# A change to a kernel

A Trainium2 kernel in raw Bass. Each change is traced through the code before it is run; then its result is given, and at the end why.

## The inputs

From the reference program:

~~~python
D_MODEL = 1024
BATCH = 1
SEQ = 1024
DEPTH = 1
DEC_BATCH = 8
DEC_SEQ = 4
PAST_LEN = 1024
PAGE_SIZE = 128
HEAD_DIM = 64
N_HEADS_A = D_MODEL // HEAD_DIM
D_ATTN = N_HEADS_A * HEAD_DIM
DILATED_BRANCHES = ((128, 1), (512, 4), (2048, 16))
MAX_WINDOW = max(w for w, _ in DILATED_BRANCHES)
BLK = 128
ATTN_SCALE = HEAD_DIM ** -0.5
N_BUCKETS = 32
MAX_EXACT = N_BUCKETS // 2
MAX_DISTANCE = MAX_WINDOW
SSM_HEAD_DIM = 64
N_HEADS_S = D_MODEL // SSM_HEAD_DIM
D_SSM = N_HEADS_S * SSM_HEAD_DIM
SSM_GROUPS = 2
D_STATE = 128
CONV_WIDTH = 4
CONV_DIM = D_SSM + 2 * SSM_GROUPS * D_STATE
SSD_CHUNK = 128
D_MIX = D_ATTN + D_SSM
D_IN_PROJ = 3 * D_ATTN + D_SSM + CONV_DIM + N_HEADS_S
D_FF = 4 * D_MODEL
EPS = 1e-6
kernel_name = 'hymba_dilated_ssd_decoder_step'
_drawn_inputs = setup_inputs
def setup_inputs(seed: int = 0) -> dict:
    key = jax.random.key(seed)
    ks = jax.random.split(key, 24)
    nrm = jax.random.normal
    win_buf = min(MAX_WINDOW, PAST_LEN)
    def gain(k, n):
        return 1.0 + 0.05 * nrm(k, (DEPTH, n), jnp.float32)
    dt0 = jnp.exp(jax.random.uniform(ks[12], (DEPTH, N_HEADS_S), jnp.float32, math.log(1e-3), math.log(1e-1)))
    return {
        'x_prompt': nrm(ks[0], (BATCH, SEQ, D_MODEL), jnp.float32),
        'x_sample': nrm(ks[1], (DEC_BATCH, DEC_SEQ, D_MODEL), jnp.float32),
        'cache_attn_k': nrm(ks[2], (DEPTH, DEC_BATCH, win_buf, N_HEADS_A, HEAD_DIM), jnp.float32),
        'cache_attn_v': nrm(ks[3], (DEPTH, DEC_BATCH, win_buf, N_HEADS_A, HEAD_DIM), jnp.float32),
        'state_conv': nrm(ks[4], (DEPTH, DEC_BATCH, CONV_WIDTH - 1, CONV_DIM), jnp.float32),
        'state_ssm': 0.1 * nrm(ks[5], (DEPTH, DEC_BATCH, N_HEADS_S, SSM_HEAD_DIM, D_STATE), jnp.float32),
        'norm_mix': gain(ks[6], D_MODEL),
        'w_in': nrm(ks[7], (DEPTH, D_MODEL, D_IN_PROJ), jnp.float32) * D_MODEL ** -0.5,
        'q_norm': gain(ks[8], HEAD_DIM),
        'k_norm': gain(ks[9], HEAD_DIM),
        'rel_bias': 0.5 * nrm(ks[10], (N_BUCKETS, N_HEADS_A), jnp.float32),
        'conv_w': nrm(ks[11], (DEPTH, CONV_WIDTH, CONV_DIM), jnp.float32) * CONV_WIDTH ** -0.5,
        'conv_b': 0.01 * nrm(ks[13], (DEPTH, CONV_DIM), jnp.float32),
        'dt_bias': dt0 + jnp.log(-jnp.expm1(-dt0)),
        'a_log': jnp.log(jax.random.uniform(ks[14], (DEPTH, N_HEADS_S), jnp.float32, 1.0, 16.0)),
        'd_skip': 1.0 + 0.1 * nrm(ks[15], (DEPTH, N_HEADS_S), jnp.float32),
        'ssm_norm': gain(ks[16], D_SSM),
        'w_out': nrm(ks[17], (DEPTH, D_MIX, D_MODEL), jnp.float32) * D_MIX ** -0.5,
        'norm_ffn': gain(ks[18], D_MODEL),
        'w_up': nrm(ks[19], (DEPTH, D_MODEL, D_FF), jnp.float32) * D_MODEL ** -0.5,
        'w_down': nrm(ks[20], (DEPTH, D_FF, D_MODEL), jnp.float32) * D_FF ** -0.5,
    }
def setup_inputs(seed=0):
    import zlib
    import numpy as np
    out = dict(_drawn_inputs(seed))
    spreads = {}
    factors = {'q_norm': 8.0, 'conv_b': 2.808}
    for name, (base, spread) in spreads.items():
        noise = np.random.default_rng([zlib.crc32(name.encode()), seed]).standard_normal(out[name].shape)
        drawn = base * np.exp(spread * noise) if base else spread * noise
        out[name] = jnp.asarray(drawn.astype(out[name].dtype))
    for name, factor in factors.items():
        out[name] = (out[name] * factor).astype(out[name].dtype)
    return out
~~~

## The kernel

This version passes the check below. Parts that the changes do not touch are left out, as marked.

~~~python
import math
from contextlib import ExitStack, contextmanager
import numpy as np
import concourse.bass as bass
from concourse import mybir
from concourse.alu_op_type import AluOpType as ALU
ACT = mybir.ActivationFunctionType
F32 = mybir.dt.float32
F32R = mybir.dt.float32r
AX = mybir.AxisListType.X
P = 128
D = 1024
KD = D // P
SEQ = 1024
NT = SEQ // P
NB_DEC, T_DEC = 8, 4
NS = NB_DEC * T_DEC
NTOK = SEQ + NS
NPAD = SEQ + P
PAST = 1024
HD = 64
NH = D // HD
# ... lines 23 to 28 left out
QK_TILES, XBC_TILES, Z_TILES = 2 * KD, XBC // P, KD
START = 1
NEG = -1e30
BRANCHES = ((128, 1), (512, 4), (2048, 16))
NBUCKET = 32
LMAX = PAST + T_DEC - 1
LLEN = LMAX + P
FAR = P
DENSE = 512
NKEY = FAR + DENSE + T_DEC
VT = (FAR + DENSE) // P
NG = 3
TG = NTOK // NG
GROUPS = tuple((g * TG, TG) for g in range(NG))
FC = 512
FT = FC // P
# ... lines 45 to 81 left out
    count = sum(((dist >= 0) & (dist <= w) & (dist % d == 0)).astype(np.int32) for w, d in BRANCHES)
# ... lines 83 to 87 left out
        self.dram = dram
# ... lines 89 to 91 left out
        self.skewed = self.sems("bias_skewed")
    def sems(self, name, n=1):
        made = [(self.part_stack or self.stack).enter_context(self.nc.semaphore(f"{name}{i}")) for i in range(n)]
        if self.part_stack:
            self.part_sems += made
            self.unprimed += made
        return made if n > 1 else made[0]
# ... lines 99 to 109 left out
                def _(pool):
                    for sem in used:
                        pool.sem_clear(sem)
# ... lines 113 to 119 left out
    def c(self, start, width, rows=P):
        return self.const[0:rows, start:start + width]
def bank(acc, c, w):
    return acc[:, c // TG * 512:c // TG * 512 + w]
def in_banks(acc):
# ... lines 125 to 140 stand in the diff
        onehot = mem.enter_context(nc.sbuf_tensor("onehot", [NBUCKET + 1, LLEN], F32))
        bias = mem.enter_context(nc.sbuf_tensor("bias_aug", [NBUCKET + 1, NH], F32))
        table = mem.enter_context(nc.sbuf_tensor("table", [NH, LLEN], F32))
        acc = mem.enter_context(nc.psum_tensor("table_ps", [P, 3 * 512], F32))
        loaded, made, copied, stored = (kit.sems(f"dist_{n}") for n in ("loaded", "made", "copied", "stored"))
        ones_set = kit.sems("dist_ones")
        with nc.Block() as block:
            @block.gpsimd
            def _(pool):
                kit.prime(pool)
            @block.sync
            def _(sp):
                sp.dma_start(onehot[:], dram["onehot"]).then_inc(loaded, 16)
                sp.dma_start(bias[0:NBUCKET, :], dram["rel_bias"]).then_inc(loaded, 16)
# ... lines 155 to 171 stand in the diff
            @block.tensor
            def _(pe):
                pe.wait_ge(loaded, START + 32)
                pe.wait_ge(ones_set, START + 1)
                for c in range(0, LLEN, 512):
                    w = min(512, LLEN - c)
                    mm = pe.matmul(acc[0:NH, c:c + w], bias[:], onehot[:, c:c + w], start=True, stop=True)
                mm.then_inc(made, 1)
            @block.scalar
# ... lines 181 to 219 stand in the diff
            @block.tensor
            def _(pe):
                for k in range(KD):
                    pe.wait_ge(squared[k % 2], START + k // 2 + 1)
                    for c, w in GROUPS:
                        mm = pe.matmul(bank(acc, c, w), kit.c(C_ONES, P), sq[:, k % 2, c:c + w],
                                       start=(k == 0), stop=(k == KD - 1))
                    mm.then_inc(summed[k % 2], 1)
            @block.vector
# ... lines 229 to 241 stand in the diff
                dve.wait_ge(lo_made[(KD - 1) % 2], START + KD // 2)
def project(kit, x_hi, x_lo, gains):
    nc, dram = kit.nc, kit.dram
    NQ, NX, NZ = QK_TILES, XBC_TILES, Z_TILES
    with ExitStack() as mem:
        def sb(n, s, d=F32):
            return mem.enter_context(nc.sbuf_tensor(n, s, d))
        w_raw, w_hi, w_lo = sb("w_raw", [P, 2, D]), sb("w_hi", [P, 2, KD, P], F32R), sb("w_lo", [P, 2, KD, P], F32R)
        out = sb("proj_out", [P, 2, NTOK])
        raw, sq, rinv = sb("proj_raw", [P, 2, NTOK]), sb("proj_sq", [P, 2, NTOK]), sb("proj_rinv", [P, 2, NTOK])
# ... lines 252 to 257 left out
        gain = sb("qk_gain", [P, 2, 1])
        eps = sb("qk_eps", [P, 1])
        acc = [mem.enter_context(nc.psum_tensor(f"proj_ps{j}", [P, 3 * 512], F32)) for j in range(2)]
        ssq = [mem.enter_context(nc.psum_tensor(f"proj_ss{j}", [P, 512], F32)) for j in range(2)]
        w_loaded, w_hi_made, w_split = (kit.sems(f"w_{n}", 2) for n in ("loaded", "hi", "split"))
        made, freed = kit.sems("proj_made", 2), kit.sems("proj_freed", 2)
        squared = kit.sems("qk_squared", 2)
        summed, rooted = kit.sems("qk_summed", 2), kit.sems("qk_rooted", 2)
        inverted, normed = kit.sems("qk_inverted", 2), kit.sems("qk_normed", 2)
        gained = kit.sems("qk_gained", 2)
        stored = kit.sems("proj_stored", 2)
        small = kit.sems("proj_small")
# ... lines 270 to 275 left out
        with nc.Block() as block:
            @block.sync
            def _(sp):
                sp.dma_start(taps[:], dram["conv_taps"]).then_inc(small, 16)
                sp.dma_start(past_s[:], dram["conv_past"]).then_inc(small, 16)
                with sp.Fori(0, (NQ + NX + NZ) // 2) as i:
                    for j in range(2):
                        sp.wait_ge(w_split[j], START + i)
                        sp.dma_start(w_raw[:, j, :], dram["w_feat"][bass.ds(2 * i + j, 1)]
                                     .rearrange("o p c -> p (o c)")).then_inc(w_loaded[j], 16)
            @block.gpsimd
            def _(pool):
                kit.prime(pool)
                with pool.Fori(0, (NQ + NX + NZ) // 2) as i:
                    for j in range(2):
# ... lines 291 to 294 left out
                        pool.tensor_copy(w_hi[:, j], raw_w).then_inc(w_hi_made[j], 1)
                        pool.wait_ge(w_hi_made[j], START + i + 1)
                        pool.tensor_tensor(w_lo[:, j], raw_w, w_hi[:, j].bitcast(F32),
# ... lines 298 to 304 stand in the diff
                        for wt, xt in ((w_hi, x_hi), (w_hi, x_lo), (w_lo, x_hi)):
                            for c, w in GROUPS:
                                first = k == 0 and wt is w_hi and xt is x_hi
# ... lines 308 to 317 stand in the diff
                        else:
                            pe.wait_ge(rooted[1], START + 2 * n + j)
                        pe.matmul(ssq[s][:, 0:w], kit.c(C_HEADONE, P), sq[:, j, c:c + w],
# ... lines 321 to 355 stand in the diff
                        act.wait_ge(made[j], START + i + base + 1)
# ... lines 357 to 367 left out
                        act.sem_inc(freed[j], 1)
                        act.wait_ge(conv[j], START + (i + 1) * WIDTH)
                        act.activation(out[:, j, :], raw[:, j, :], ACT.Silu,
# ... lines 371 to 376 stand in the diff
                        act.wait_ge(made[j], START + i + zbase + 1)
                        act.wait_ge(stored[j], START + 16 * (i + zbase))
                        act.activation(grouped(out[:, j, :]), in_banks(acc[j]), ACT.Silu).then_inc(z_silu[j], 1)
# ... lines 380 to 439 left out
def project_tokens(kit, x_hi, x_lo):
    nc, dram = kit.nc, kit.dram
    NTT = NT + 1
    NV = D + NH
# ... lines 444 to 456 stand in the diff
            @block.sync
# ... lines 458 to 475 stand in the diff
                    j = t % 2
                    if t >= 2:
                        pe.wait_ge(v_copied[j], START + t // 2)
# ... lines 479 to 485 stand in the diff
                                w = min(TG, NV - c)
                                mm = pe.matmul(bank(acc[j], c, w), xt[:, k, tok], wt[:, k, c:c + w],
                                               start=(k == 0 and wt is w_hi and xt is x_hi),
                                               stop=(k == KD - 1 and xt is x_lo))
# ... lines 490 to 495 stand in the diff
                    if t >= 2:
                        act.wait_ge(stored[j], START + 16 * (t // 2))
# ... lines 498 to 511 left out
                for j in range(2):
# ... lines 513 to 518 stand in the diff
                    dve.wait_ge(v_copied[j], START + t // 2 + 1)
                    dve.tensor_tensor(dt_raw[:, t, :], bank(acc[j], D, TG)[:, D % TG:NV - D // TG * TG], bias[:],
# ... lines 521 to 529 left out
def attend_prompt(kit):
    nc, dram = kit.nc, kit.dram
# ... lines 532 to 535 left out
    for _, _, qt, _ in items:
        row = [(total + n, b0, min(4, qt + 1 - b0)) for n, b0 in enumerate(range(0, qt + 1, 4))]
# ... lines 538 to 544 stand in the diff
        q_raw, k_raw, v_raw = sb("att_q", [P, 2, 2, SEQ]), sb("att_k", [P, 2, 2, SEQ]), sb("att_v", [P, 2, NT, P])
# ... lines 546 to 548 left out
        bias = sb("att_bias", [P, 2, 2, SEQ])
# ... lines 550 to 552 left out
        oT = sb("att_oT", [P, 2, SEQ])
# ... lines 554 to 560 stand in the diff
        flipped, hi_kept, lo_kept = (kit.sems(f"att_{n}", 2) for n in ("flipped", "hi", "lo"))
# ... lines 562 to 568 left out
                yield tuple(k if 0 <= k < N else None for k in (n + first, n + second, n + third))
# ... lines 570 to 580 stand in the diff
                                sp.dma_start(q_raw[rows, jp, h, :], dram["qk"][bass.ds(pair * P + h * HD, HD), 0:SEQ]
# ... lines 582 to 591 stand in the diff
                with pool.Fori(0, NPAIR // 2) as i:
# ... lines 593 to 647 left out
            def _(dve):
                def bias_max(i, n):
# ... lines 650 to 656 stand in the diff
# ... lines 657 to 753 left out
def attend_sample(kit):
    nc, dram = kit.nc, kit.dram
    R = NH * T_DEC
    LAST = NB_DEC // 2 - 1
    VD = 2
    with ExitStack() as mem:
        def sb(n, s, d=F32):
            return mem.enter_context(nc.sbuf_tensor(n, s, d))
# ... lines 762 to 767 left out
        bias = sb("sa_bias", [R, NKEY])
# ... lines 769 to 781 left out
        inverted, normed = kit.sems("sa_inverted", 2), kit.sems("sa_normed", 2)
        flipped, hi_kept, lo_kept = (kit.sems(f"sa_{n}", 2) for n in ("flipped", "hi", "lo"))
        multiplied, owned, gathered, o_kept = (kit.sems(f"sa_{n}", 2) for n in
                                               ("multiplied", "owned", "gathered", "okept"))
        stored = kit.sems("sa_stored")
# ... lines 787 to 979 left out
    nc, dram = kit.nc, kit.dram
    HG = NH // 2
    with ExitStack() as mem:
        def sb(n, s, d=F32):
            return mem.enter_context(nc.sbuf_tensor(n, s, d))
# ... lines 985 to 995 left out
        loaded = kit.sems("ssd_loaded", 2)
# ... lines 997 to 1003 left out
        stored, state_stored = kit.sems("ssd_stored", 2), kit.sems("ssd_ststored")
# ... lines 1005 to 1017 left out
                def store(i, j):
                    sp.wait_ge(gated[j], START + i + 1)
                    sp.dma_start(dram["mix"][D:2 * D, bass.ds((2 * i + j) * P, P)].rearrange("(f p) t -> p f t", p=P),
                                 yT[:, j]).then_inc(stored[j], 16)
# ... lines 1022 to 1176 left out
            def _(pool):
                kit.prime(pool)
            @block.sync
            def _(sp):
                sp.dma_start(dram["ssm_p"], state[:]).then_inc(state_stored, 16)
                sp.wait_ge(state_stored, START + 16)
def scan_sample(kit, neg_a, skip):
    nc, dram = kit.nc, kit.dram
    with ExitStack() as mem:
        def sb(n, s, d=F32):
            return mem.enter_context(nc.sbuf_tensor(n, s, d))
# ... lines 1188 to 1200 left out
        loaded, state_loaded = kit.sems("ss_loaded"), kit.sems("ss_stloaded", 2)
# ... lines 1202 to 1208 left out
        y_turned, stored = kit.sems("ss_yturned"), kit.sems("ss_stored")
        def heads(ap):
            return ap.rearrange("p (h c) -> p h c", h=NH)
        def per_head(ap, rows, w=HD):
# ... lines 1213 to 1215 left out
            def _(pool):
                kit.prime(pool)
# ... lines 1218 to 1360 left out
def out_project(kit, h, gain):
    nc, dram = kit.nc, kit.dram
    KM = 2 * KD
    with ExitStack() as mem:
        def sb(n, s, d=F32):
# ... lines 1366 to 1379 stand in the diff
                def _(pool):
                    kit.prime(pool)
# ... lines 1382 to 1414 stand in the diff
                        g = k // (KD // 2)
                        pe.wait_ge(squared[k % 2], START + k // 2 + 1)
                        for c, w in GROUPS:
                            mm = pe.matmul(bank(acc[g], c, w), kit.c(C_ONES, P), sq[:, k % 2, c:c + w],
                                           start=(k % (KD // 2) == 0), stop=(k % (KD // 2) == KD // 2 - 1))
# ... lines 1420 to 1440 stand in the diff
            w_lo = tmp.enter_context(nc.sbuf_tensor("wo_lo", [P, 2, KM // 2, P], F32R))
            acc = [tmp.enter_context(nc.psum_tensor(f"wo_ps{g}", [P, 3 * 512], F32)) for g in range(2)]
            w_loaded, w_hi_made, w_split, w_used = (kit.sems(f"wo_{n}", 2) for n in ("loaded", "hi", "split", "used"))
            made, added, x_loaded = kit.sems("wo_made", 2), kit.sems("wo_added", 2), kit.sems("wo_x")
            with nc.Block() as block:
                @block.sync
                def _(sp):
                    sp.dma_start(h[:], dram["x"].rearrange("(f p) t -> p f t", p=P)).then_inc(x_loaded, 16)
                    with sp.Fori(0, KD) as i:
                        for s in range(2):
                            sp.wait_ge(w_split[s], START + i)
                            sp.dma_start(w_raw[:, s, :], dram["w_out"][bass.ds(i, 1), :, s * D:(s + 1) * D]
                                         .rearrange("o p c -> p (o c)")).then_inc(w_loaded[s], 16)
# ... lines 1454 to 1493 left out
def feed_forward(kit, h, x_hi, x_lo):
    nc, dram = kit.nc, kit.dram
    with ExitStack() as mem:
        def sb(n, s, d=F32):
            return mem.enter_context(nc.sbuf_tensor(n, s, d))
        w_raw, w_hi, w_lo = sb("wf_raw", [P, 2, D]), sb("wf_hi", [P, 2, KD, P], F32R), sb("wf_lo", [P, 2, KD, P], F32R)
        r_hi, r_lo = sb("r_hi", [P, FT, NTOK], F32R), sb("r_lo", [P, FT, NTOK], F32R)
        relu, r_sq = sb("relu", [P, 2, NTOK]), sb("r_sq", [P, 2, NTOK])
        acc = [mem.enter_context(nc.psum_tensor(f"ff_ps{j}", [P, 3 * 512], F32)) for j in range(2)]
        w_loaded, w_hi_made, w_split = (kit.sems(f"wf_{n}", 2) for n in ("loaded", "hi", "split"))
        w_used = kit.sems("wf_used", 2)
        up_made, relued, squared, hi_made, split = (kit.sems(f"ff_{n}", 2) for n in ("up", "relu", "sq", "hi", "split"))
        down_made, added = kit.sems("ff_down", 2), kit.sems("ff_added", 2)
        stored = kit.sems("ff_stored")
# ... lines 1508 to 1510 left out
            def _(sp):
                with sp.Fori(0, NFC) as i:
                    for n in range(2 * FT):
                        j = n % 2
                        sp.wait_ge(w_split[j], START + UN * i + n // 2)
                        src = dram["w_up"] if n < FT else dram["w_down"]
                        sp.dma_start(w_raw[:, j, :], src[bass.ds(FT * i + n % FT, 1)]
                                     .rearrange("o p c -> p (o c)")).then_inc(w_loaded[j], 16)
# ... lines 1519 to 1608 left out
            def _(pool):
                kit.prime(pool)
            @block.sync
            def _(sp):
                sp.dma_start(dram["y"].rearrange("(f p) t -> p f t", p=P), h[:]).then_inc(stored, 16)
                sp.wait_ge(stored, START + 16)
def prepare_parameters(kit, small, neg_a):
    nc, dram = kit.nc, kit.dram
    loaded, made = kit.sems("param_loaded"), kit.sems("param_made")
    with nc.Block() as block:
        @block.gpsimd
        def _(pool):
            kit.prime(pool)
        @block.sync
        def _(sp):
            sp.dma_start(small[:], dram["params"]).then_inc(loaded, 16)
            sp.dma_start(neg_a[:], dram["a_log"].partition_broadcast(P)).then_inc(loaded, 16)
        @block.scalar
        def _(act):
            act.wait_ge(loaded, START + 32)
            act.activation(neg_a[:], neg_a[:], ACT.Exp).then_inc(made, 1)
        @block.vector
        def _(dve):
            dve.wait_ge(made, START + 1)
            dve.tensor_scalar(neg_a[:], neg_a[:], -1.0, None, ALU.mult).then_inc(made, 1)
            dve.tensor_scalar(small[:, PAR_Q:PAR_Q + KD], small[:, PAR_Q:PAR_Q + KD], HD ** -0.5, None,
                              ALU.mult).then_inc(made, 1)
            dve.wait_ge(made, START + 3)
PAR_MIX, PAR_Q, PAR_K, PAR_FFN, PAR_SSM, PAR_SKIP = (KD * n for n in range(6))
PAR_END = 6 * KD
def build(nc, dram):
    with ExitStack() as stack:
        kit = Kit(nc, stack, dram)
        small = stack.enter_context(nc.sbuf_tensor("params", [P, PAR_END], F32))
# ... lines 1643 to 1657 stand in the diff
            attend_prompt(kit)
# ... lines 1659 to 1662 left out
        with kit.part(), ExitStack() as mem:
            h = mem.enter_context(nc.sbuf_tensor("h", [P, KD, NTOK], F32))
# ... lines 1665 to 1671 stand in the diff
    t = w.reshape(k // rows_of_tile, rows_of_tile, n // cols_of_tile, cols_of_tile)
# ... lines 1673 to 1679 left out
    w_tok = np.concatenate([v, dt], axis=1).reshape(KD, P, D + NH)
# ... lines 1681 to 1717 left out
    arrays, dram = {}, {}
    for name, a in lay_out(inputs).items():
        arrays[f"in_{name}"] = a
        dram[name] = nc.dram_tensor(f"in_{name}", a.shape, F32, kind="ExternalInput").ap()
    for name, shape in _OUTS.items():
        dram[name] = nc.dram_tensor(f"out_{name}", shape, F32, kind="ExternalOutput").ap()
    for name, shape in _SCRATCH.items():
        dram[name] = nc.dram_tensor(f"tmp_{name}", shape, F32).ap()
    build(nc, dram)
    r = run_bass_kernel_spmd(nc, [arrays], core_ids=[0]).results[0]
    y, qk, v, tail = r["out_y"], r["out_qk"], r["out_v"], r["out_conv_tail"]
# ... lines 1729 to 1743 left out
~~~

## The check

Each version is built for the chip and then run in the instruction-level simulator with its race detector on. The run must end, and the outputs must be finite and agree with the reference within bounds. A version can fail by a data race, a semaphore race, a deadlock, NaN or inf, wrong values, a read of memory that it has not written, or a refusal by the build. The simulator fills memory that was never written with NaN and refuses most reads of bytes that still belong to an earlier tile.

## Change 1, to the kernel above

~~~diff
--- before.py
+++ after.py
@@ -125,16 +125,23 @@
     return acc[:].rearrange("p (g c) -> p g c", g=NG)[:, :, 0:TG]
 def grouped(ap):
     return ap.rearrange("p (g c) -> p g c", g=NG)
-def load_constants(kit):
+def load_constants(kit, x, x_loaded):
     nc = kit.nc
+    primed = kit.sems("primed")
     with nc.Block() as block:
         @block.gpsimd
         def _(pool):
             kit.prime(pool)
+            pool.sem_inc(primed, 1)
         @block.sync
         def _(sp):
             sp.dma_start(kit.const[:], kit.dram["consts"]).then_inc(kit.const_loaded, 16)
             sp.wait_ge(kit.const_loaded, 16)
+        @block.scalar
+        def _(act):
+            act.wait_ge(primed, START + 1)
+            for k in range(KD):
+                act.dma_start(x[:, k, :], kit.dram["x"][k * P:(k + 1) * P, :]).then_inc(x_loaded[k], 16)
 def distance_table(kit):
     nc, dram = kit.nc, kit.dram
     with ExitStack() as mem:
@@ -155,17 +162,6 @@
                 sp.wait_ge(copied, START + 1)
                 sp.dma_start(dram["table"], table[:]).then_inc(stored, 16)
                 sp.wait_ge(stored, START + 16)
-                table_of, rows = dram["table"].tensor, dram["bias_rows"].rearrange("(h p) c -> h p c", h=NH)
-                sp.dma_start(rows, bass.AP(table_of, LMAX - (NT - 1) * P, [[LLEN, NH], [-1, P], [1, SEQ]])
-                             ).then_inc(kit.skewed, 16)
-                rows = dram["bias_sample"].rearrange("(h t) c -> h t c", h=NH)
-                for t in range(T_DEC):
-                    sp.dma_start(rows[:, t, 0:FAR].rearrange("h (g r) -> h g r", r=4),
-                                 bass.AP(table_of, LMAX - PAST - t, [[LLEN, NH], [16, FAR // 4], [1, 4]])
-                                 ).then_inc(kit.skewed, 16)
-                    sp.dma_start(rows[:, t, FAR:NKEY],
-                                 bass.AP(table_of, LMAX - DENSE - t, [[LLEN, NH], [1, DENSE + T_DEC]])
-                                 ).then_inc(kit.skewed, 16)
             @block.vector
             def _(dve):
                 dve.memset(bias[NBUCKET:NBUCKET + 1, :], 1.0).then_inc(ones_set, 1)
@@ -181,39 +177,49 @@
             def _(act):
                 act.wait_ge(made, START + 1)
                 act.activation(table[:], acc[0:NH, 0:LLEN], ACT.Copy).then_inc(copied, 1)
-def rms_split(kit, name, x, loads, gain, x_hi, x_lo):
+def skew_rows(kit, eng, heads):
+    dram = kit.dram
+    for head in heads:
+        eng.dma_start(dram["bias_rows"][head * P:(head + 1) * P, :],
+                      bass.AP(dram["table"].tensor, head * LLEN + LMAX - (NT - 1) * P, [[-1, P], [1, SEQ]])
+                      ).then_inc(kit.skewed, 16)
+def skew_sample(kit, eng):
+    dram = kit.dram
+    table_of, rows = dram["table"].tensor, dram["bias_sample"].rearrange("(h t) c -> h t c", h=NH)
+    for t in range(T_DEC):
+        eng.dma_start(rows[:, t, 0:FAR].rearrange("h (g r) -> h g r", r=4),
+                      bass.AP(table_of, LMAX - PAST - t, [[LLEN, NH], [16, FAR // 4], [1, 4]])
+                      ).then_inc(kit.skewed, 16)
+        eng.dma_start(rows[:, t, FAR:NKEY],
+                      bass.AP(table_of, LMAX - DENSE - t, [[LLEN, NH], [1, DENSE + T_DEC]])
+                      ).then_inc(kit.skewed, 16)
+def rms_split(kit, name, x, loaded, gain, x_hi, x_lo):
     nc = kit.nc
     with ExitStack() as mem:
         sq = mem.enter_context(nc.sbuf_tensor(f"{name}_sq", [P, 2, NTOK], F32))
-        rinv = mem.enter_context(nc.sbuf_tensor(f"{name}_rinv", [P, NTOK], F32))
+        rms = mem.enter_context(nc.sbuf_tensor(f"{name}_rms", [P, NTOK], F32))
         u = mem.enter_context(nc.sbuf_tensor(f"{name}_u", [P, 2, NTOK], F32))
         eps = mem.enter_context(nc.sbuf_tensor(f"{name}_eps", [P, 1], F32))
         acc = mem.enter_context(nc.psum_tensor(f"{name}_ps", [P, 3 * 512], F32))
-        loaded = kit.sems(f"{name}_loaded", KD)
         squared, summed = kit.sems(f"{name}_squared", 2), kit.sems(f"{name}_summed", 2)
-        rooted, inverted = kit.sems(f"{name}_rooted"), kit.sems(f"{name}_inverted")
+        rooted = kit.sems(f"{name}_rooted")
         scaled, hi_made, lo_made = (kit.sems(f"{name}_{n}", 2) for n in ("scaled", "hi", "lo"))
         eps_set = kit.sems(f"{name}_eps")
         with nc.Block() as block:
             @block.gpsimd
             def _(pool):
                 kit.prime(pool)
-            @block.sync
-            def _(sp):
-                for k, pairs in enumerate(loads):
-                    for dst, src in pairs:
-                        sp.dma_start(dst, src).then_inc(loaded[k], 16)
             @block.scalar
             def _(act):
                 for k in range(KD):
-                    if loads:
-                        act.wait_ge(loaded[k], START + 16 * len(loads[k]))
+                    if loaded:
+                        act.wait_ge(loaded[k], START + 16)
                     if k >= 2:
                         act.wait_ge(summed[k % 2], START + k // 2)
                     act.activation(sq[:, k % 2, :], x[:, k, :], ACT.Square).then_inc(squared[k % 2], 1)
                 act.wait_ge(summed[(KD - 1) % 2], START + KD // 2)
                 act.wait_ge(eps_set, START + 1)
-                act.activation(grouped(rinv[:]), in_banks(acc), ACT.Sqrt, bias=eps[:], scale=1.0 / D).then_inc(rooted, 1)
+                act.activation(grouped(rms[:]), in_banks(acc), ACT.Sqrt, bias=eps[:], scale=1.0 / D).then_inc(rooted, 1)
                 for k in range(KD):
                     act.wait_ge(scaled[k % 2], START + k // 2 + 1)
                     act.activation(x_hi[:, k, 0:NTOK], u[:, k % 2, :], ACT.Copy).then_inc(hi_made[k % 2], 1)
@@ -229,13 +235,15 @@
             def _(dve):
                 dve.memset(eps[:], EPS).then_inc(eps_set, 1)
                 dve.wait_ge(rooted, START + 1)
-                dve.reciprocal(rinv[:], rinv[:]).then_inc(inverted, 1)
-                dve.wait_ge(inverted, START + 1)
-                for k in range(KD):
+                def scale(k):
                     if k >= 2:
                         dve.wait_ge(lo_made[k % 2], START + k // 2)
                     dve.scalar_tensor_tensor(out=u[:, k % 2, :], in0=x[:, k, :], scalar=gain[:, k:k + 1],
-                                             in1=rinv[:], op0=ALU.mult, op1=ALU.mult).then_inc(scaled[k % 2], 1)
+                                             in1=rms[:], op0=ALU.mult, op1=ALU.divide).then_inc(scaled[k % 2], 1)
+                scale(0)
+                for k in range(KD):
+                    if k + 1 < KD:
+                        scale(k + 1)
                     dve.wait_ge(hi_made[k % 2], START + k // 2 + 1)
                     dve.tensor_tensor(x_lo[:, k, 0:NTOK], u[:, k % 2, :], x_hi[:, k, 0:NTOK].bitcast(F32),
                                       ALU.subtract).then_inc(lo_made[k % 2], 1)
@@ -298,7 +306,7 @@
                                            ALU.subtract).then_inc(w_split[j], 1)
             @block.tensor
             def _(pe):
-                def main(n, j):
+                def main(n, j, beside=()):
                     pe.wait_ge(w_split[j], START + n + 1)
                     pe.wait_ge(freed[j], START + n)
                     for k in range(KD):
@@ -308,10 +316,13 @@
                                 last = k == KD - 1 and wt is w_lo
                                 mm = pe.matmul(bank(acc[j], c, w), wt[:, j, k, :], xt[:, k, c:c + w],
                                                start=first, stop=last)
+                        if beside and k in (1, 3):
+                            head_sums(*beside, (0, 1) if k == 1 else (2,))
                     mm.then_inc(made[j], 1)
-                def head_sums(n, j):
+                def head_sums(n, j, groups):
                     pe.wait_ge(squared[j], START + n + 1)
-                    for g, (c, w) in enumerate(GROUPS):
+                    for g in groups:
+                        c, w = GROUPS[g]
                         s = g % 2
                         if s == 0:
                             pe.wait_ge(rooted[0], START + 2 * (2 * n + j) + g // 2)
@@ -321,35 +332,48 @@
                                   start=True, stop=True).then_inc(summed[s], 1)
                 main(0, 0)
                 with pe.Fori(0, NQ // 2 - 1) as i:
-                    main(i, 1)
-                    head_sums(i, 0)
-                    main(i + 1, 0)
-                    head_sums(i, 1)
-                main(NQ // 2 - 1, 1)
-                head_sums(NQ // 2 - 1, 0)
-                head_sums(NQ // 2 - 1, 1)
-                with pe.Fori(NQ // 2, (NQ + NX + NZ) // 2) as i:
+                    main(i, 1, (i, 0))
+                    main(i + 1, 0, (i, 1))
+                main(NQ // 2 - 1, 1, (NQ // 2 - 1, 0))
+                main(NQ // 2, 0, (NQ // 2 - 1, 1))
+                main(NQ // 2, 1)
+                with pe.Fori(NQ // 2 + 1, (NQ + NX + NZ) // 2) as i:
                     main(i, 0)
                     main(i, 1)
             @block.scalar
             def _(act):
                 act.wait_ge(zeroed, START + 4)
-                with act.Fori(0, NQ // 2) as i:
-                    for j in range(2):
-                        act.wait_ge(made[j], START + i + 1)
-                        act.wait_ge(normed[j], START + i)
-                        act.activation(grouped(raw[:, j, :]), in_banks(acc[j]), ACT.Copy)
-                        act.activation(grouped(sq[:, j, :]), in_banks(acc[j]), ACT.Square).then_inc(squared[j], 1)
-                        act.wait_ge(squared[j], START + i + 1)
-                        act.sem_inc(freed[j], 1)
-                        for g, (c, w) in enumerate(GROUPS):
-                            s = g % 2
-                            n = 2 * (2 * i + j) + g // 2 if s == 0 else 2 * i + j
-                            act.wait_ge(summed[s], START + n + 1)
-                            act.activation(rinv[:, j, c:c + w], ssq[s][:, 0:w], ACT.Sqrt, bias=eps[:],
-                                           scale=1.0 / HD).then_inc(rooted[s], 1)
-                        act.wait_ge(normed[j], START + i + 1)
-                        act.dma_start(dram["qk"][bass.ds((2 * i + j) * P, P), :], out[:, j, :]).then_inc(stored[j], 16)
+                def copy(i, j):
+                    act.wait_ge(made[j], START + i + 1)
+                    act.wait_ge(normed[j], START + i)
+                    act.activation(grouped(raw[:, j, :]), in_banks(acc[j]), ACT.Copy)
+                    act.activation(grouped(sq[:, j, :]), in_banks(acc[j]), ACT.Square).then_inc(squared[j], 1)
+                    act.wait_ge(squared[j], START + i + 1)
+                    act.sem_inc(freed[j], 1)
+                def roots(i, j):
+                    for g, (c, w) in enumerate(GROUPS):
+                        s = g % 2
+                        n = 2 * (2 * i + j) + g // 2 if s == 0 else 2 * i + j
+                        act.wait_ge(summed[s], START + n + 1)
+                        act.activation(rinv[:, j, c:c + w], ssq[s][:, 0:w], ACT.Sqrt, bias=eps[:],
+                                       scale=1.0 / HD).then_inc(rooted[s], 1)
+                def store(i, j):
+                    act.wait_ge(normed[j], START + i + 1)
+                    act.dma_start(dram["qk"][bass.ds((2 * i + j) * P, P), :], out[:, j, :]).then_inc(stored[j], 16)
+                copy(0, 0)
+                roots(0, 0)
+                with act.Fori(0, NQ // 2 - 1) as i:
+                    copy(i, 1)
+                    store(i, 0)
+                    roots(i, 1)
+                    copy(i + 1, 0)
+                    store(i, 1)
+                    roots(i + 1, 0)
+                copy(NQ // 2 - 1, 1)
+                store(NQ // 2 - 1, 0)
+                roots(NQ // 2 - 1, 1)
+                store(NQ // 2 - 1, 1)
+                skew_rows(kit, act, range(0, NH // 2))
                 base, pairs = tile_range("xbc")
                 with act.Fori(0, pairs) as i:
                     for j in range(2):
@@ -371,6 +395,8 @@
                                        bias=tap[:, j, WIDTH:WIDTH + 1]).then_inc(activated[j], 1)
                         act.wait_ge(activated[j], START + i + 1)
                         act.dma_start(dram["xbc"][bass.ds((2 * i + j) * P, P), :], out[:, j, :]).then_inc(stored[j], 16)
+                skew_rows(kit, act, range(NH // 2, NH))
+                skew_sample(kit, act)
                 zbase, zpairs = tile_range("z")
                 with act.Fori(0, zpairs) as i:
                     for j in range(2):
@@ -444,13 +470,14 @@
     with ExitStack() as mem:
         def sb(n, s, d=F32):
             return mem.enter_context(nc.sbuf_tensor(n, s, d))
-        w_raw = sb("wv_raw", [P, 2, NV])
+        WS = 4
+        w_raw = sb("wv_raw", [P, WS, NV])
         w_hi, w_lo = sb("wv_hi", [P, KD, NV], F32R), sb("wv_lo", [P, KD, NV], F32R)
         v_out = sb("v_out", [P, 2, D])
         dt_raw, dt_abs, dt_exp, dt_all = (sb(n, [P, NTT, NH]) for n in ("dt_raw", "dt_abs", "dt_exp", "dt_all"))
         bias = sb("dt_bias", [P, NH])
         acc = [mem.enter_context(nc.psum_tensor(f"v_ps{j}", [P, 3 * 512], F32)) for j in range(2)]
-        w_loaded, w_hi_made, w_split = (kit.sems(f"wv_{n}", 2) for n in ("loaded", "hi", "split"))
+        w_loaded, w_hi_made, w_split = (kit.sems(f"wv_{n}", WS) for n in ("loaded", "hi", "split"))
         made, v_copied, dt_copied, stored = (kit.sems(f"v_{n}", 2) for n in ("made", "copied", "dt", "stored"))
         small, soft, dt_stored = kit.sems("dt_small"), kit.sems("dt_soft"), kit.sems("dt_stored")
         with nc.Block() as block:
@@ -458,18 +485,12 @@
             def _(sp):
                 sp.dma_start(bias[:], dram["dt_bias"].partition_broadcast(P)).then_inc(small, 16)
                 for k in range(KD):
-                    if k >= 2:
-                        sp.wait_ge(w_split[k % 2], START + k // 2)
-                    sp.dma_start(w_raw[:, k % 2, :], dram["w_tok"][k]).then_inc(w_loaded[k % 2], 16)
+                    if k >= WS:
+                        sp.wait_ge(w_split[k % WS], START + k // WS)
+                    sp.dma_start(w_raw[:, k % WS, :], dram["w_tok"][k]).then_inc(w_loaded[k % WS], 16)
             @block.gpsimd
             def _(pool):
                 kit.prime(pool)
-                for k in range(KD):
-                    pool.wait_ge(w_loaded[k % 2], START + 16 * (k // 2 + 1))
-                    pool.tensor_copy(w_hi[:, k, :], w_raw[:, k % 2, :]).then_inc(w_hi_made[k % 2], 1)
-                    pool.wait_ge(w_hi_made[k % 2], START + k // 2 + 1)
-                    pool.tensor_tensor(w_lo[:, k, :], w_raw[:, k % 2, :], w_hi[:, k, :].bitcast(F32),
-                                       ALU.subtract).then_inc(w_split[k % 2], 1)
             @block.tensor
             def _(pe):
                 for t in range(NTT):
@@ -479,7 +500,7 @@
                         pe.wait_ge(dt_copied[j], START + t // 2)
                     for k in range(KD):
                         if t == 0:
-                            pe.wait_ge(w_split[k % 2], START + k // 2 + 1)
+                            pe.wait_ge(w_split[k % WS], START + k // WS + 1)
                         tok = slice(t * P, (t + 1) * P)
                         for wt, xt in ((w_hi, x_hi), (w_lo, x_hi), (w_hi, x_lo)):
                             for c in range(0, NV, TG):
@@ -490,6 +511,9 @@
                     mm.then_inc(made[j], 1)
             @block.scalar
             def _(act):
+                for k in range(KD):
+                    act.wait_ge(w_loaded[k % WS], START + 16 * (k // WS + 1))
+                    act.activation(w_hi[:, k, :], w_raw[:, k % WS, :], ACT.Copy).then_inc(w_hi_made[k % WS], 1)
                 for t in range(NTT):
                     j = t % 2
                     act.wait_ge(made[j], START + t // 2 + 1)
@@ -513,6 +537,10 @@
                     act.wait_ge(stored[j], START + 16 * ((NTT + 1 - j) // 2))
             @block.vector
             def _(dve):
+                for k in range(KD):
+                    dve.wait_ge(w_hi_made[k % WS], START + k // WS + 1)
+                    dve.tensor_tensor(w_lo[:, k, :], w_raw[:, k % WS, :], w_hi[:, k, :].bitcast(F32),
+                                      ALU.subtract).then_inc(w_split[k % WS], 1)
                 dve.wait_ge(small, START + 16)
                 for t in range(NTT):
                     j = t % 2
@@ -538,7 +566,7 @@
         total += len(row)
         pieces.append(row)
     SLOT_PIECES = total // 2
-    LOADS = 8 + 1 + 2
+    LOADS = 8 + 1
     with ExitStack() as mem:
         def sb(n, s, d=F32):
             return mem.enter_context(nc.sbuf_tensor(n, s, d))
@@ -554,7 +582,7 @@
         s_ps = [mem.enter_context(nc.psum_tensor(f"att_s_ps{j}", [P, 1024], F32)) for j in range(2)]
         t_ps = [mem.enter_context(nc.psum_tensor(f"att_t_ps{j}", [P, 512], F32)) for j in range(2)]
         pv_ps = [mem.enter_context(nc.psum_tensor(f"att_pv_ps{j}", [P, 512], F32)) for j in range(2)]
-        loaded, stored, pair_done = (kit.sems(f"att_{n}", 2) for n in ("loaded", "stored", "pair"))
+        loaded, bias_loaded, stored, pair_done = (kit.sems(f"att_{n}", 2) for n in ("loaded", "bias", "stored", "pair"))
         cast, split, prepared = (kit.sems(f"att_{n}", 2) for n in ("cast", "split", "prepared"))
         scored, biased, negated, exped = (kit.sems(f"att_{n}", 2) for n in ("scored", "biased", "negated", "exped"))
         inverted, normed = kit.sems("att_inverted", 2), kit.sems("att_normed", 2)
@@ -570,11 +598,11 @@
         with nc.Block() as block:
             @block.sync
             def _(sp):
-                sp.wait_ge(kit.skewed, 16 * (1 + 2 * T_DEC))
+                sp.wait_ge(kit.skewed, 16 * (NH + 2 * T_DEC))
                 with sp.Fori(0, NPAIR // 2) as i:
                     for jp in range(2):
                         pair = 2 * i + jp
-                        sp.wait_ge(pair_done[jp], START + i)
+                        sp.wait_ge(prepared[jp], START + i)
                         for h in range(2):
                             for half in range(2):
                                 rows = slice(half * HD, (half + 1) * HD)
@@ -582,10 +610,12 @@
                                              ).then_inc(loaded[jp], 16)
                                 sp.dma_start(k_raw[rows, jp, h, :], dram["qk"][bass.ds(pair * P + (D + h * HD), HD), 0:SEQ]
                                              ).then_inc(loaded[jp], 16)
-                            sp.dma_start(bias[:, jp, h, :], dram["bias_rows"][bass.ds((2 * pair + h) * P, P), :]
-                                         ).then_inc(loaded[jp], 16)
                         sp.dma_start(v_raw[:, jp], dram["v"][0:SEQ, bass.ds(pair * P, P)]
                                      .rearrange("(t p) c -> p t c", p=P)).then_inc(loaded[jp], 16)
+                        sp.wait_ge(pair_done[jp], START + i)
+                        for h in range(2):
+                            sp.dma_start(bias[:, jp, h, :], dram["bias_rows"][bass.ds((2 * pair + h) * P, P), :]
+                                         ).then_inc(bias_loaded[jp], 16)
             @block.gpsimd
             def _(pool):
                 kit.prime(pool)
@@ -650,7 +680,7 @@
                     jp, m, qt, h = items[n]
                     j, w = m % 2, (qt + 1) * P
                     if qt == 0 and h == 0:
-                        dve.wait_ge(loaded[jp], START + LOADS * 16 * (i + 1))
+                        dve.wait_ge(bias_loaded[jp], START + 2 * 16 * (i + 1))
                     dve.wait_ge(scored[j], START + nth(i, m) + 1)
                     dve.wait_ge(exped[j], START + nth(i, m))
                     kit.settle(dve)
@@ -1366,14 +1396,14 @@
             return mem.enter_context(nc.sbuf_tensor(n, s, d))
         m_hi, m_lo = sb("mix_hi", [P, KM, NTOK], F32R), sb("mix_lo", [P, KM, NTOK], F32R)
         eps = sb("mix_eps", [P, 1])
-        loaded, hi_made, split = (kit.sems(f"mix_{n}", 2) for n in ("loaded", "hi", "split"))
-        squared, summed = kit.sems("mix_squared", 2), kit.sems("mix_summed", 2)
-        rooted, inverted = kit.sems("mix_rooted"), kit.sems("mix_inverted")
-        reloaded, scaled = kit.sems("mix_reloaded", 2), kit.sems("mix_scaled", 2)
-        eps_set, hi2, split2 = kit.sems("mix_eps"), kit.sems("mix_hi2", 2), kit.sems("mix_split2", 2)
+        loaded, hi_made, lo_made = (kit.sems(f"mix_{n}", 2) for n in ("loaded", "hi", "lo"))
+        ssd_loaded, ssd_hi_made = kit.sems("mix_ssd", KD), kit.sems("mix_ssdhi", 2)
+        squared, summed, scaled = (kit.sems(f"mix_{n}", 2) for n in ("squared", "summed", "scaled"))
+        rooted, inverted, eps_set = (kit.sems(f"mix_{n}") for n in ("rooted", "inverted", "eps"))
         with ExitStack() as tmp:
             sq, raw, rinv = (tmp.enter_context(nc.sbuf_tensor(f"mix_{n}", [P, 2, NTOK], F32))
                              for n in ("sq", "raw", "rinv"))
+            ssd = h
             acc = [tmp.enter_context(nc.psum_tensor(f"mix_ps{g}", [P, 3 * 512], F32)) for g in range(2)]
             with nc.Block() as block:
                 @block.gpsimd
@@ -1382,33 +1412,29 @@
                 @block.sync
                 def _(sp):
                     for k in range(KD):
+                        sp.dma_start(ssd[:, k, :], dram["mix"][D + k * P:D + (k + 1) * P, :]).then_inc(ssd_loaded[k], 16)
+                    for k in range(KD):
                         if k >= 2:
-                            sp.wait_ge(squared[k % 2], START + k // 2)
-                        sp.dma_start(raw[:, k % 2, :], dram["mix"][D + k * P:D + (k + 1) * P, :]).then_inc(loaded[k % 2], 16)
-                    for k in range(KM):
-                        if k < 2:
-                            sp.wait_ge(squared[k % 2], START + KD // 2)
-                        else:
-                            sp.wait_ge(split[k % 2], START + k // 2)
-                        sp.dma_start(raw[:, k % 2, :], dram["mix"][k * P:(k + 1) * P, :]).then_inc(reloaded[k % 2], 16)
+                            sp.wait_ge(lo_made[k % 2], START + k // 2)
+                        sp.dma_start(raw[:, k % 2, :], dram["mix"][k * P:(k + 1) * P, :]).then_inc(loaded[k % 2], 16)
                 @block.scalar
                 def _(act):
                     for k in range(KD):
-                        act.wait_ge(loaded[k % 2], START + 16 * (k // 2 + 1))
+                        act.wait_ge(ssd_loaded[k], START + 16)
                         if k >= 2:
                             act.wait_ge(summed[k % 2], START + k // 2)
-                        act.activation(sq[:, k % 2, :], raw[:, k % 2, :], ACT.Square).then_inc(squared[k % 2], 1)
+                        act.activation(sq[:, k % 2, :], ssd[:, k, :], ACT.Square).then_inc(squared[k % 2], 1)
+                        act.wait_ge(loaded[k % 2], START + 16 * (k // 2 + 1))
+                        act.activation(m_hi[:, k, :], raw[:, k % 2, :], ACT.Copy).then_inc(hi_made[k % 2], 1)
                     act.wait_ge(eps_set, START + 1)
-                    act.wait_ge(summed[0], START + KD // 2)
-                    act.wait_ge(summed[1], START + KD // 2)
+                    for g in range(2):
+                        act.wait_ge(summed[g], START + KD // 2)
                     for g in range(2):
                         last = act.activation(grouped(rinv[:, g, :]), in_banks(acc[g]), ACT.Sqrt, bias=eps[:], scale=2.0 / D)
                     last.then_inc(rooted, 1)
-                    for k in range(KM):
-                        act.wait_ge(reloaded[k % 2], START + 16 * (k // 2 + 1))
-                        if k >= KD:
-                            act.wait_ge(scaled[k % 2], START + (k - KD) // 2 + 1)
-                        act.activation(m_hi[:, k, :], raw[:, k % 2, :], ACT.Copy).then_inc(hi_made[k % 2], 1)
+                    for k in range(KD):
+                        act.wait_ge(scaled[k % 2], START + k // 2 + 1)
+                        act.activation(m_hi[:, KD + k, :], ssd[:, k, :], ACT.Copy).then_inc(ssd_hi_made[k % 2], 1)
                 @block.tensor
                 def _(pe):
                     for k in range(KD):
@@ -1420,21 +1446,27 @@
                         mm.then_inc(summed[k % 2], 1)
                 @block.vector
                 def _(dve):
+                    def scale(k):
+                        dve.scalar_tensor_tensor(out=ssd[:, k, :], in0=ssd[:, k, :], scalar=gain[:, k:k + 1],
+                                                 in1=rinv[:, k // (KD // 2), :], op0=ALU.mult,
+                                                 op1=ALU.mult).then_inc(scaled[k % 2], 1)
                     dve.memset(eps[:], EPS).then_inc(eps_set, 1)
+                    for k in range(KD):
+                        dve.wait_ge(hi_made[k % 2], START + k // 2 + 1)
+                        dve.tensor_tensor(m_lo[:, k, :], raw[:, k % 2, :], m_hi[:, k, :].bitcast(F32),
+                                          ALU.subtract).then_inc(lo_made[k % 2], 1)
                     dve.wait_ge(rooted, START + 1)
                     dve.reciprocal(rinv[:], rinv[:]).then_inc(inverted, 1)
                     dve.wait_ge(inverted, START + 1)
-                    for k in range(KM):
-                        if k >= KD:
-                            dve.wait_ge(reloaded[k % 2], START + 16 * (k // 2 + 1))
-                            dve.scalar_tensor_tensor(out=raw[:, k % 2, :], in0=raw[:, k % 2, :],
-                                                     scalar=gain[:, k - KD:k - KD + 1],
-                                                     in1=rinv[:, (k - KD) // (KD // 2), :],
-                                                     op0=ALU.mult, op1=ALU.mult).then_inc(scaled[k % 2], 1)
-                        dve.wait_ge(hi_made[k % 2], START + k // 2 + 1)
-                        dve.tensor_tensor(m_lo[:, k, :], raw[:, k % 2, :], m_hi[:, k, :].bitcast(F32),
-                                          ALU.subtract).then_inc(split[k % 2], 1)
-                    dve.wait_ge(split[1], START + KM // 2)
+                    scale(0)
+                    for k in range(KD):
+                        if k + 1 < KD:
+                            scale(k + 1)
+                        dve.wait_ge(ssd_hi_made[k % 2], START + k // 2 + 1)
+                        dve.tensor_tensor(m_lo[:, KD + k, :], ssd[:, k, :], m_hi[:, KD + k, :].bitcast(F32),
+                                          ALU.subtract).then_inc(lo_made[k % 2], 1)
+                    for g in range(2):
+                        dve.wait_ge(lo_made[g], START + KD)
         with ExitStack() as tmp:
             w_raw = tmp.enter_context(nc.sbuf_tensor("wo_raw", [P, 2, KM // 2 * P], F32))
             w_hi = tmp.enter_context(nc.sbuf_tensor("wo_hi", [P, 2, KM // 2, P], F32R))
@@ -1643,15 +1675,16 @@
         neg_a = stack.enter_context(nc.sbuf_tensor("neg_a", [P, NH], F32))
         skip = small[:, PAR_SKIP:PAR_SKIP + KD]
         with kit.part(), ExitStack() as mem:
-            load_constants(kit)
+            x_loaded = kit.sems("x_loaded", KD)
+            x_hi = mem.enter_context(nc.sbuf_tensor("u_hi", [P, KD, NPAD], F32R))
+            x_lo = mem.enter_context(nc.sbuf_tensor("u_lo", [P, KD, NPAD], F32R))
+            x_mem = mem.enter_context(ExitStack())
+            x = x_mem.enter_context(nc.sbuf_tensor("x", [P, KD, NTOK], F32))
+            load_constants(kit, x, x_loaded)
             prepare_parameters(kit, small, neg_a)
             distance_table(kit)
-            x_hi = mem.enter_context(nc.sbuf_tensor("u_hi", [P, KD, NPAD], F32R))
-            x_lo = mem.enter_context(nc.sbuf_tensor("u_lo", [P, KD, NPAD], F32R))
-            with ExitStack() as tmp:
-                x = tmp.enter_context(nc.sbuf_tensor("x", [P, KD, NTOK], F32))
-                loads = [[(x[:, k, :], dram["x"][k * P:(k + 1) * P, :])] for k in range(KD)]
-                rms_split(kit, "mixnorm", x, loads, small[:, PAR_MIX:PAR_MIX + KD], x_hi, x_lo)
+            rms_split(kit, "mixnorm", x, x_loaded, small[:, PAR_MIX:PAR_MIX + KD], x_hi, x_lo)
+            x_mem.close()
             project(kit, x_hi, x_lo, small[:, PAR_Q:PAR_Q + QK_TILES])
             project_tokens(kit, x_hi, x_lo)
         with kit.part():
@@ -1665,7 +1698,7 @@
             out_project(kit, h, small[:, PAR_SSM:PAR_SSM + KD])
             x_hi = mem.enter_context(nc.sbuf_tensor("uf_hi", [P, KD, NTOK], F32R))
             x_lo = mem.enter_context(nc.sbuf_tensor("uf_lo", [P, KD, NTOK], F32R))
-            rms_split(kit, "ffnnorm", h, [], small[:, PAR_FFN:PAR_FFN + KD], x_hi, x_lo)
+            rms_split(kit, "ffnnorm", h, None, small[:, PAR_FFN:PAR_FFN + KD], x_hi, x_lo)
             feed_forward(kit, h, x_hi, x_lo)
 def tiles(w, rows_of_tile, cols_of_tile):
     k, n = w.shape
~~~

### Trace

1. Hunks in order.
- `load_constants`: new semaphore `primed`; ACT loads `x` in 8 DMAs counted on `x_loaded[k]`.
- `distance_table`: the skew DMAs leave SP and become `skew_rows` and `skew_sample`.
- `rms_split`: loads, `inverted` and the reciprocal go; `rms` is divided by; `scale(k+1)` is issued before split k.
- `project` PE: head sums move inside `main` at k = 1 and 3. ACT: `copy`, `roots` and `store` are staggered, and skew DMAs are added.
- `project_tokens`: 4 `w_raw` slots; hi moves to ACT, lo to DVE.
- `attend_prompt`: LOADS is 9; new `bias_loaded`; q/k/v loads wait on `prepared`; the skewed total changes.
- `out_project`: the SSD half is kept in `h` as `ssd`; the semaphores are rebuilt.
- `build`: `x` is allocated early and freed with `x_mem.close()`.

2. Can the x DMAs land before their semaphores are primed? `x_loaded` and `primed` are both made before the first Block, so `kit.prime(pool)` covers both; its body is left out. `pool.sem_inc(primed, 1)` then follows, and ACT waits for START + 1 = 2. Each later wait, `START + 16` = 17, needs the priming and its whole DMA. One DMA per semaphore rules out mixed partial counts.

3. Do the x bytes survive until use? `x` is entered after `u_hi` and `u_lo`, stays allocated through `prepare_parameters` and `distance_table`, and closes after `rms_split`. It is the newest of those three. Space here: 2*36864 + 33792 = 107520 B, plus small temporaries, well below 208 KiB. DVE reads x after `rooted`, which follows ACT's waits on all eight loads.

4. `rms_split` values: (x * gain) / rms equals the former product with the reciprocal. All three tensors are in SBUF and span 128 partitions. No page restricts `divide` here; the Trainium skill lists DIVIDE among the Vector ALU operations. Slots of u: scale(0) and scale(1) fill both. Before scale(2), DVE waits for lo_made[0] >= START+1, and that split was issued in trip k=0 after `hi_made[0]`, so ACT has also read slot 0. Middle trip k=4: scale(5) waits lo_made[1] >= START+2, covering k=1 and 3. Last trip k=7 issues no scale. No wait precedes its producer on the queue. The second call passes `None`, so load waits are skipped for `h`, which has already been computed.

5. PE order in `project`: NQ=16, XBC_TILES=1536/128=12, NZ=8. The mains are (0,0); for i=0..6 (i,1),(i+1,0); (7,1); (8,0); (8,1); then 9..17. Each j sees n=0..17 once. Local `mm` in `main` is not replaced by `head_sums`, so `made` rides the last main matmul at k=7. The accumulators take 6 banks and `ssq` takes 2, 8 in total. A `start=True` in ssq therefore clears no bits of an open acc group.

6. Can the staggering deadlock? Trip i=0: main(0,1) at k=1 waits squared[0] >= START+1, from copy(0,0), which needs only made[0]. Groups 0 and 1 are summed; ACT's roots(0,0) raises rooted[0] to START+1. Group 2 at k=3 waits exactly START + 0 + 1. ACT then sits in copy(0,1) until made[1], which PE reaches. store(0,0) waits normed[0], which follows the roots already issued. main(1,0) needs freed[0] >= START+1, given by copy(0,0). Inside it, sums for (0,1) wait squared[1], given by copy(0,1), and rooted[0] >= START+2, reached by group 2 of roots(0,0). Group 2 waits START+3. No cycle.

7. Last QK trips: main(7,1) carries sums (7,0), whose rooted[0] needs are START+28 and +29; 14 earlier tiles give 28. main(8,0) waits freed[0] >= START+8, raised by copy(7,0) in ACT trip i=6, and its sums need squared[1] >= START+8 from copy(7,1), issued before store(7,0). main(8,1) needs freed[1] >= START+8 from the same copy. These close.

8. Are `sq`, `raw` and `rinv` overwritten too soon? copy(i+1,0) writes sq[0] after ACT waited on summed for all three groups of (i,0). It waits normed[0] >= START+i+1 before raw[0], and roots(i+1,0) follows that, protecting rinv[0]. For j=1 the same holds with normed[1] >= START+i. DVE's QK code is left out; its required stores are issued: store(i,0) precedes roots(i,1), and store(i,1) precedes roots(i+1,0). Out slots keep their order.

9. Skew addresses: base offset 1027 - 896 = 131; reach is 131-127=4 to 131+1023=1154, inside LLEN=1155. Destinations are 128 rows per head, 16 heads, disjoint. `table` is complete because SP waited `stored` before that Block ended. Count: 16 + 8 = 24 DMAs, 384; the new wait is 16*(16+8)=384, with no START, and `skewed` was created outside a part. It demands every increment, so interleaved DMA completions cannot satisfy it early. `attend_sample`'s own reads come after that Block.

10. `project_tokens`: k=0..3 fill slots 0..3; k=4 waits w_split[0] >= START+1; k=7 waits w_split[3] >= START+1. ACT's waits are START+16, then +32. DVE waits hi_made at 1 then 2, and PE the same on w_split. DVE's lo wait implies that ACT has read the slot, so w_split licenses reuse. Space: 73728 + 16640 + 66560 + 8192 + about 2.4 KB is about 167.5 KB, the constants and parameters apart, within the limit. ACT and DVE do weights before token work and need nothing from PE for them.

11. `attend_prompt`: eight q/k DMAs plus v give 9, matching LOADS; two bias DMAs match `2 * 16 * (i + 1)`. Is `prepared[jp] >= START+i` enough to overwrite q, k and v raw? The increments and readers stand in lines left out; the name and the single per-pair count fit, but this cannot be proved here. Bias still waits `pair_done[jp]`. On SP for i=1, jp=0, raw loads go out, then pair_done[0] >= START+1 waits for pair (0,0), whose loads and bias are already issued; pair (0,1) is likewise complete. That ordering closes deadlock on SP.

12. `out_project`: `ssd = h` holds 8 loads with one semaphore each. ACT k=2 waits summed[0] >= START+1 and loaded[0] >= START+32; SP issues that load after lo_made[0] >= START+1, given by DVE's first loop. Sqrt waits both summed at START+4, so all Squares of ssd are read before DVE scales in place after `rooted`. Scaled, ACT copy and `ssd_hi_made` reach START+4 per parity. lo_made gets 4+4 per parity, equal to START+KD. m_hi and m_lo cover 0..7 and 8..15. The next Block loads x into h only after DVE's last waits. Space is unchanged: sq, raw and rinv keep their shapes.

13. Semaphore names gain an index, so `mix_lo0` and `att_bias0` do not equal tensor names. First-part semaphores grow by a handful.

14. Weighing: no printed line yields a race, cycle or wrong value. The riskiest new access is the early overwrite of q/k/v raw, resting on `sp.wait_ge(prepared[jp], START + i)` with hidden increments. The densest visible change, the head sums, closes on `pe.wait_ge(rooted[0], START + 2 * (2 * n + j) + g // 2)`. The forecast is a pass.

Verdict before the run: it passes the check (chance of passing: 82 in 100).

### Result

The version was refused by the build.

~~~text
ValueError: I-1187: neuron-cc cannot compile the DMA traced at kernel.py:183. Its source access pattern on tmp_table is [[-1, 128], [1, 1024]] ([step, count] in elements, after Bass reshaped it to match the other side), starting at element 131. Dim 0 has a step of -1, and only a later dim may step backwards through DRAM. Issue one DMA for each step of dim 0, or copy in forward order and reorder afterwards (a matmul with a flipped identity reverses the partitions of finite values).
  line 1760, in kernel: r = run_bass_kernel_spmd(nc, [arrays], core_ids=[0]).results[0]
~~~

## Trying a fix

The build refuses the source of a DMA from `tmp_table`: [[-1, 128], [1, 1024]], starting at element 131. Those numbers belong to `skew_rows` for head 0: 0*LLEN + 1027 - 896 = 131, P = 128 rows going backwards and SEQ = 1024 columns. The removed DMA in `distance_table` had `[LLEN, NH]` in front, so its -1 was in dim 1. The change issued one DMA per head, dropped that dim and left `[-1, P]` as dim 0; all sixteen heads share the slip. A repair must put a forward step in dim 0 again and count the new DMAs. Grouping the eight heads of each call supplies it and keeps both ACT batches where the change put them; one DMA per row would need 2048. Two row DMAs then replace sixteen, so the wait in `attend_prompt` must fall to 16 * (2 + 2 * T_DEC). `skew_sample` already leads with `[LLEN, NH]`.

~~~diff
--- before.py
+++ after.py
@@ -180,8 +180,9 @@
 def skew_rows(kit, eng, heads):
     dram = kit.dram
-    for head in heads:
-        eng.dma_start(dram["bias_rows"][head * P:(head + 1) * P, :],
-                      bass.AP(dram["table"].tensor, head * LLEN + LMAX - (NT - 1) * P, [[-1, P], [1, SEQ]])
-                      ).then_inc(kit.skewed, 16)
+    first, count = heads[0], len(heads)
+    rows = dram["bias_rows"][first * P:(first + count) * P, :].rearrange("(h p) c -> h p c", h=count)
+    eng.dma_start(rows, bass.AP(dram["table"].tensor, first * LLEN + LMAX - (NT - 1) * P,
+                                [[LLEN, count], [-1, P], [1, SEQ]])
+                  ).then_inc(kit.skewed, 16)
 def skew_sample(kit, eng):
     dram = kit.dram
@@ -599,5 +600,5 @@
             @block.sync
             def _(sp):
-                sp.wait_ge(kit.skewed, 16 * (NH + 2 * T_DEC))
+                sp.wait_ge(kit.skewed, 16 * (2 + 2 * T_DEC))
                 with sp.Fori(0, NPAIR // 2) as i:
                     for jp in range(2):
~~~

Dim 0 now steps forward by LLEN = 1155 over eight heads, with -1 in dim 1 as in the version that passed. The two DMAs start at elements 131 and 9371 and fill disjoint halves of `bias_rows`. Two row DMAs and eight sample DMAs give 160, exactly the new wait, so no deadlock follows. The refusal came before any simulation, so the early q/k/v reload after `prepared`, whose increments are left out, could still fail. A pass is more likely. Chance of passing: 77 in 100.

The patched version was refused by the build.

~~~text
DOES NOT COMPILE: (TensorScalarPtr: I-269)Source Kernel "kernel:"File "kernel.py",line 242 [INTERNAL_ERROR] [NCC_IXCG864] ISA check failed
 6# 0x0000559BE25CB59B in bin/walrus_driver
[cut]
~~~

### A second try, on top of the first

The first fault is gone: no message names `tmp_table`, and codegen now shows a second refusal that it hid. Codegen fails the ISA check on the TensorScalarPtr I-269 from kernel.py line 242; the message is cut after the stack. Counted from the hunk header, with one line added by the first patch, 242 is the `dve.scalar_tensor_tensor` in `rms_split`. There the change replaced the product with the inverted root by `in1=rms[:], op0=ALU.mult, op1=ALU.divide`. The same form with two multiplies passed before, so the divide is the operand that the check can object to. A repair must supply 1 / rms before that instruction: the reciprocal and its `inverted` wait return, once per call, while the early loads of `x` and the `scale(k + 1)` ordering stay. No other printed line divides.

~~~diff
--- before.py
+++ after.py
@@ -204,5 +204,5 @@
         acc = mem.enter_context(nc.psum_tensor(f"{name}_ps", [P, 3 * 512], F32))
         squared, summed = kit.sems(f"{name}_squared", 2), kit.sems(f"{name}_summed", 2)
-        rooted = kit.sems(f"{name}_rooted")
+        rooted, inverted = kit.sems(f"{name}_rooted"), kit.sems(f"{name}_inverted")
         scaled, hi_made, lo_made = (kit.sems(f"{name}_{n}", 2) for n in ("scaled", "hi", "lo"))
         eps_set = kit.sems(f"{name}_eps")
@@ -237,9 +237,11 @@
                 dve.memset(eps[:], EPS).then_inc(eps_set, 1)
                 dve.wait_ge(rooted, START + 1)
+                dve.reciprocal(rms[:], rms[:]).then_inc(inverted, 1)
+                dve.wait_ge(inverted, START + 1)
                 def scale(k):
                     if k >= 2:
                         dve.wait_ge(lo_made[k % 2], START + k // 2)
                     dve.scalar_tensor_tensor(out=u[:, k % 2, :], in0=x[:, k, :], scalar=gain[:, k:k + 1],
-                                             in1=rms[:], op0=ALU.mult, op1=ALU.divide).then_inc(scaled[k % 2], 1)
+                                             in1=rms[:], op0=ALU.mult, op1=ALU.mult).then_inc(scaled[k % 2], 1)
                 scale(0)
                 for k in range(KD):
~~~

Both operations are multiplies again, a form that compiled in the version before the change. `inverted` is made before the Block, so `kit.prime` covers it, and the wait for START + 1 orders the reciprocal before scale(0) reads `rms`. Each call adds one semaphore and no memory. Nothing has been simulated yet: a race from the early q/k/v reload after `prepared`, or from the staggered `project`, may still show. A pass stays likelier. Chance of passing: 80 in 100.

The patched version passed the check.

The pass confirms both cures for the check, the simulated order and values included; the version was not run on a chip. `ALU.mult` in place of divide and the restored reciprocal came in together, and no run tested them apart; in the refused instruction itself only `op1` differs. The patch gives up one DMA per head and the division without a reciprocal. The second try calls the divide "the operand"; `op1=ALU.divide` is an operation. The wait on `inverted` is needed, since `scale(0)` reads `rms`.

## Why change 1 failed

Two build rules decide. The first message states one: a DMA may step backwards through DRAM only in a later dim. The second message says only that the ISA check failed on the instruction at line 242, the `dve.scalar_tensor_tensor`. That the divide is what it refuses follows from the last patch, in which `op1` is all that differs in that instruction and the build accepts it. Before the change, `[LLEN, NH]` stood in front of `[-1, P]`, and a separate `dve.reciprocal` let both operations be `ALU.mult`. No bound or semaphore was at fault.

On a chip. The build refuses this version, so no program exists and nothing reaches a chip.

The trace in hindsight. Step 9 went wrong. It computed base 131 and reach 4 to 1154, counted 24 DMAs, and stopped there. It never asked whether `[[-1, P], [1, SEQ]]` is a legal source for a DMA, although the removed line `[[LLEN, NH], [-1, P], [1, SEQ]]` stood in the same diff. Correct addresses were taken for a legal pattern.

Step 4 closed `op1=ALU.divide` on "No page restricts", which is the absence of a rule. In the Trainium skill's Vector engine page, DIVIDE is an ALU operation inside the iterative Reciprocal program; that does not show that this instruction accepts a divide. The second run refused it, and the patched version with two multiplies passed.

Step 14 ranked the `prepared` wait as the riskiest access; that wait stays in the patched version, which passed with the race detector on. The recounted semaphore values in steps 6, 7 and 12 hold.

To carry over. When a change splits a DMA over DRAM and drops its outermost dim, compare the old and new access patterns dim by dim: a negative step that was in a later dim may now be dim 0, which the build refuses. Likewise, treat an ALU operation that is new to an instruction as unproven: an engine that has the operation need not accept it in that instruction.
